# Forgetting-attention key bias: the per-head cumulative rows are formed in one small product and spread to all partitions through a DRAM round trip

A Trainium2 kernel in raw Bass, reviewed for correctness before it was run.

## The reference

~~~python
import math
import jax, jax.numpy as jnp
from jax import lax
import numpy as np
D_MODEL = 1024
BATCH = 1
SEQ = 256
DEPTH = 4
HEAD_DIM = 128
N_HEADS = D_MODEL // HEAD_DIM
N_DIFF_HEADS = D_MODEL // (2 * HEAD_DIM)
D_FF = 2816
ROPE_THETA = 500000.0
ROT_DIM = HEAD_DIM // 4
Q_BLOCK = 128
N_MIXERS = 3
EPS = 1e-6
NEG = -1e30
SB_NEG = -1e4
N_SB = (DEPTH + 2) // 3
N_DIFF = (DEPTH + 1) // 3
N_FOX = DEPTH // 3
kernel_name = "hybrid_sb_diff_fox_macaron"
F32 = jnp.float32
def rms_norm(x, g):
    xf = x.astype(F32)
    y = xf * lax.rsqrt(jnp.mean(xf * xf, axis=-1, keepdims=True) + EPS)
    return (y * g.astype(F32)).astype(x.dtype)
def swiglu(x, w_gate, w_up, w_down):
    return (jax.nn.silu(x @ w_gate) * (x @ w_up)) @ w_down
def partial_rope(x, pos):
    half = ROT_DIM // 2
    inv = ROPE_THETA ** (-jnp.arange(half, dtype=F32) * 2.0 / ROT_DIM)
    ang = pos.astype(F32)[:, None] * inv[None, :]
    cos = jnp.cos(ang)[None, :, None, :]
    sin = jnp.sin(ang)[None, :, None, :]
    xr = x[..., :ROT_DIM].astype(F32)
    x1, x2 = xr[..., :half], xr[..., half:]
    rot = jnp.concatenate([x1 * cos - x2 * sin, x2 * cos + x1 * sin], axis=-1).astype(x.dtype)
    return jnp.concatenate([rot, x[..., ROT_DIM:]], axis=-1)
def to_heads(t, n_heads):
    B, S, W = t.shape
    return t.reshape(B, S, n_heads, W // n_heads).transpose(0, 2, 1, 3)
def from_heads(t):
    B, H, S, d = t.shape
    return t.transpose(0, 2, 1, 3).reshape(B, S, H * d)
def block_mask(i, n_keys, strict):
    qpos = i * Q_BLOCK + jnp.arange(Q_BLOCK)
    kpos = jnp.arange(n_keys)
    if strict:
        return kpos[None, :] < qpos[:, None]
    return kpos[None, :] <= qpos[:, None]
def rev_excl_cumsum(a, n_kb):
    a4 = a.reshape(*a.shape[:-1], n_kb, Q_BLOCK)
    ar = jnp.arange(Q_BLOCK)
    upper = (ar[None, :] > ar[:, None]).astype(F32)
    within = jnp.einsum('...nc,dc->...nd', a4, upper)
    br = jnp.arange(n_kb)
    upper_b = (br[None, :] > br[:, None]).astype(F32)
    later_blocks = jnp.einsum('...n,mn->...m', jnp.sum(a4, axis=-1), upper_b)
    return (within + later_blocks[..., None]).reshape(a.shape)
def stick_breaking_attention(q, k, v):
    S = q.shape[2]
    scale = HEAD_DIM ** -0.5
    outs = []
    for i in range(S // Q_BLOCK):
        n_keys = (i + 1) * Q_BLOCK
        qb = q[:, :, i * Q_BLOCK:n_keys]
        z = jnp.einsum('bhqd,bhkd->bhqk', qb, k[:, :, :n_keys], preferred_element_type=F32) * scale
        z = jnp.where(block_mask(i, n_keys, strict=True), z, SB_NEG)
        log_one_minus = jax.nn.log_sigmoid(-z)
        w = jnp.exp(z + log_one_minus + rev_excl_cumsum(log_one_minus, i + 1))
        outs.append(jnp.einsum('bhqk,bhkd->bhqd', w.astype(v.dtype), v[:, :, :n_keys]))
    return jnp.concatenate(outs, axis=2)
def differential_attention(q, k, v, lam):
    B, H2, S, _ = q.shape
    Hd = H2 // 2
    scale = HEAD_DIM ** -0.5
    outs = []
    for i in range(S // Q_BLOCK):
        n_keys = (i + 1) * Q_BLOCK
        qb = q[:, :, i * Q_BLOCK:n_keys]
        s = jnp.einsum('bhqd,bhkd->bhqk', qb, k[:, :, :n_keys], preferred_element_type=F32) * scale
        s = jnp.where(block_mask(i, n_keys, strict=False), s, NEG)
        p = jax.nn.softmax(s, axis=-1).reshape(B, Hd, 2, Q_BLOCK, n_keys)
        a = p[:, :, 0] - lam * p[:, :, 1]
        outs.append(jnp.einsum('bhqk,bhkd->bhqd', a.astype(v.dtype), v[:, :, :n_keys]))
    return jnp.concatenate(outs, axis=2)
def forgetting_attention(q, k, v, log_f):
    S = q.shape[2]
    scale = HEAD_DIM ** -0.5
    c = jnp.cumsum(log_f.astype(F32), axis=-1)
    outs = []
    for i in range(S // Q_BLOCK):
        n_keys = (i + 1) * Q_BLOCK
        qb = q[:, :, i * Q_BLOCK:n_keys]
        s = jnp.einsum('bhqd,bhkd->bhqk', qb, k[:, :, :n_keys], preferred_element_type=F32) * scale
        s = s + c[:, :, i * Q_BLOCK:n_keys, None] - c[:, :, None, :n_keys]
        s = jnp.where(block_mask(i, n_keys, strict=False), s, NEG)
        p = jax.nn.softmax(s, axis=-1)
        outs.append(jnp.einsum('bhqk,bhkd->bhqd', p.astype(v.dtype), v[:, :, :n_keys]))
    return jnp.concatenate(outs, axis=2)
def setup_inputs(seed: int = 0) -> dict:
    key = jax.random.key(seed)
    ks = jax.random.split(key, 13)
    D, F = D_MODEL, D_FF
    x = jax.random.normal(ks[0], (BATCH, SEQ, D), F32)
    norm_g = 1.0 + 0.02 * jax.random.normal(ks[1], (DEPTH, 3, D), F32)
    final_g = 1.0 + 0.02 * jax.random.normal(ks[2], (D,), F32)
    ffn_w_gate = jax.random.normal(ks[3], (DEPTH, 2, D, F), F32) * D ** -0.5
    ffn_w_up = jax.random.normal(ks[4], (DEPTH, 2, D, F), F32) * D ** -0.5
    ffn_w_down = jax.random.normal(ks[5], (DEPTH, 2, F, D), F32) * F ** -0.5
    w_qkv = jax.random.normal(ks[6], (DEPTH, D, 3 * D), F32) * D ** -0.5
    w_o = jax.random.normal(ks[7], (DEPTH, D, D), F32) * D ** -0.5
    diff_lambda = 0.1 * jax.random.normal(ks[8], (N_DIFF, 4, HEAD_DIM), F32)
    diff_subln_g = 1.0 + 0.02 * jax.random.normal(ks[9], (N_DIFF, 2 * HEAD_DIM), F32)
    fox_w_f = jax.random.normal(ks[10], (N_FOX, D, N_HEADS), F32) * 0.5 * D ** -0.5
    fox_b_f = 2.0 + 0.1 * jax.random.normal(ks[11], (N_FOX, N_HEADS), F32)
    return {"x": x, "norm_g": norm_g, "final_g": final_g,
            "ffn_w_gate": ffn_w_gate, "ffn_w_up": ffn_w_up, "ffn_w_down": ffn_w_down,
            "w_qkv": w_qkv, "w_o": w_o,
            "diff_lambda": diff_lambda, "diff_subln_g": diff_subln_g,
            "fox_w_f": fox_w_f, "fox_b_f": fox_b_f}
def reference(x, norm_g, final_g, ffn_w_gate, ffn_w_up, ffn_w_down, w_qkv, w_o,
              diff_lambda, diff_subln_g, fox_w_f, fox_b_f):
    S = x.shape[1]
    pos = jnp.arange(S)
    for i in range(DEPTH):
        kind = i % N_MIXERS
        j = i // N_MIXERS
        x = x + 0.5 * swiglu(rms_norm(x, norm_g[i, 0]), ffn_w_gate[i, 0], ffn_w_up[i, 0], ffn_w_down[i, 0])
        h = rms_norm(x, norm_g[i, 1])
        q, k, v = jnp.split(h @ w_qkv[i], 3, axis=-1)
        if kind == 0:
            mix = from_heads(stick_breaking_attention(
                to_heads(q, N_HEADS), to_heads(k, N_HEADS), to_heads(v, N_HEADS)))
        elif kind == 1:
            B_, S_, _ = q.shape
            qh = partial_rope(q.reshape(B_, S_, 2 * N_DIFF_HEADS, HEAD_DIM), pos).transpose(0, 2, 1, 3)
            kh = partial_rope(k.reshape(B_, S_, 2 * N_DIFF_HEADS, HEAD_DIM), pos).transpose(0, 2, 1, 3)
            vh = to_heads(v, N_DIFF_HEADS)
            lam_init = 0.8 - 0.6 * math.exp(-0.3 * i)
            lp = diff_lambda[j].astype(F32)
            lam = jnp.exp(jnp.sum(lp[0] * lp[1])) - jnp.exp(jnp.sum(lp[2] * lp[3])) + lam_init
            o = differential_attention(qh, kh, vh, lam)
            o = rms_norm(o, diff_subln_g[j]) * (1.0 - lam_init)
            mix = from_heads(o)
        else:
            log_f = jax.nn.log_sigmoid((h @ fox_w_f[j] + fox_b_f[j]).astype(F32))
            mix = from_heads(forgetting_attention(
                to_heads(q, N_HEADS), to_heads(k, N_HEADS), to_heads(v, N_HEADS),
                log_f.transpose(0, 2, 1)))
        x = x + mix @ w_o[i]
        x = x + 0.5 * swiglu(rms_norm(x, norm_g[i, 2]), ffn_w_gate[i, 1], ffn_w_up[i, 1], ffn_w_down[i, 1])
    return rms_norm(x, final_g)
_drawn_inputs = setup_inputs
def setup_inputs(seed=0):
    import zlib
    import numpy as np
    out = dict(_drawn_inputs(seed))
    spreads = {}
    factors = {'final_g': 7.805, 'diff_subln_g': 14.876, 'fox_b_f': 31.064, 'fox_w_f': 8.0}
    for name, (base, spread) in spreads.items():
        noise = np.random.default_rng([zlib.crc32(name.encode()), seed]).standard_normal(out[name].shape)
        drawn = base * np.exp(spread * noise) if base else spread * noise
        out[name] = __import__('jax').numpy.asarray(drawn.astype(out[name].dtype))
    for name, factor in factors.items():
        out[name] = (out[name] * factor).astype(out[name].dtype)
    return out
~~~

## The kernel before

This version passed the check below.

Parts that the change does not touch are left out, as marked.

~~~python
import math
from contextlib import ExitStack
import numpy as np
import concourse.bass as bass
from concourse import mybir
F32 = mybir.dt.float32
F32R = mybir.dt.float32r
ALU = mybir.AluOpType
ACT = mybir.ActivationFunctionType
AX_X = mybir.AxisListType.X
P = 128
D, T, FF, DEPTH = 1024, 256, 2816, 4
HD = 128
DT = D // P
TB = T // P
COLS = 256
CHUNK = DT * COLS
HALF = CHUNK // 2
UNITS = FF // COLS
SEVEN = 2, 5, 8
PLAIN = [s for s in range(UNITS) if s not in SEVEN and s - 1 not in SEVEN]
PAIRS = D // COLS
FFN_CHUNKS = 3 * UNITS + 3 * len(SEVEN)
ATT_CHUNKS = 4 * PAIRS
CHUNKS = DEPTH * (2 * FFN_CHUNKS + ATT_CHUNKS)
NORMS = 3 * DEPTH + 1
V_BANK = 2, 3, 2, 0
APART = 1, 2, 0, 3
BANKS = 4
HALF_D = D // 2
FIRST_KS = DT // 2
EARLY_LOADS = 20
CONSTS = 6
IDLE_TURNS = 20
IDLE_BETWEEN = 8
RAW = 4
DMA_SCRATCH = 8192
RING = 6
SCALE = HD ** -0.5
EPS = 1e-6
NEG = -1e30
TRI = T + P
ROWS = slice(0, P), slice(P, TRI)
STICK, DIFF, FOX = range(3)
KINDS = [i % 3 for i in range(DEPTH)]
LAM_INIT = 0.8 - 0.6 * math.exp(-0.3 * KINDS.index(DIFF))
ROT = 32
C_ONES, C_IDENT, C_LATER, C_CUM = 0, 128, 256, 384
C_STRICT_T, C_CAUSAL, C_COS, C_SIN = 640, 1024, 1408, 1664
C_END = 1920
HALVES_SWAPPED = [(i + ROT // 2) % ROT for i in range(ROT)]
ATT_ORDER = ([("v", 0), ("v", 1), ("q", 0), ("k", 0), ("v", 2), ("v", 3), ("q", 1), ("k", 1)]
             + [x for j in range(2, PAIRS) for x in (("q", j), ("k", j), ("o", j - 2))]
             + [("o", PAIRS - 2), ("o", PAIRS - 1)])
FORMS = "t1", "t3", "t2", "t4"
PARTS = "b11", "t1", "t2", "b21", "t3", "t4", "b22"
PAIR_ORDER = *PARTS[:5], "down", *PARTS[5:]
# ... lines 58 to 69 left out
FFN_ORDER = ffn_order()
# ... lines 71 to 99 left out
SUMS, EXTRA = RAW, RAW + 1
# ... lines 101 to 128 left out
USES, LOADS = plan()
def trunk(nc, stream, x_in, gains, consts, lam_in, subln_in, wf_in, bf_in, final_in, out):
    with ExitStack() as ctx:
        def sb(name, shape, dt=F32):
            return ctx.enter_context(nc.sbuf_tensor(name, shape, dt))
        def sem(name):
            return ctx.enter_context(nc.semaphore(name))
        with ExitStack() as attention_ctx:
            v = attention_ctx.enter_context(nc.sbuf_tensor("v", [P, TB, D], F32))
            q_t = attention_ctx.enter_context(nc.sbuf_tensor("q_t", [P, 2, T], F32))
            k_t = attention_ctx.enter_context(nc.sbuf_tensor("k_t", [P, 2, T], F32))
            w_t = attention_ctx.enter_context(nc.sbuf_tensor("w_t", [P, 2, TRI], F32))
            r_diag = attention_ctx.enter_context(nc.sbuf_tensor("r_diag", [P, T], F32))
# ... lines 142 to 149 left out
        with ExitStack() as form_ctx:
            scratch_r = form_ctx.enter_context(nc.sbuf_tensor("scratch_r", [P, 4, 2 * TRI], F32R))
            wide_r = form_ctx.enter_context(nc.sbuf_tensor("wide_r", [P, DT * TRI], F32R))
# ... lines 153 to 156 left out
        with ExitStack() as cst_ctx:
            cst_r = cst_ctx.enter_context(nc.sbuf_tensor("cst_r", [P, C_END], F32R))
# ... lines 159 to 184 left out
        acc = ctx.enter_context(nc.psum_tensor("acc", [P, 4, 512], F32))
        work = ctx.enter_context(nc.psum_tensor("work", [P, 4, 512], F32))
# ... lines 187 to 210 left out
        v_psum, v_ready = sem("v_psum"), sem("v_ready")
        qk_psum, qk_ready = sem("qk_psum"), sem("qk_ready")
        rope_in = sem("rope_in")
        scores_psum = sem("scores_psum")
        scores_ready = sem("scores_ready")
        exp_ready = sem("exp_ready")
        mix_in = sem("mix_in")
        later_ready, stick_ready, stick_hi_ready = sem("later_ready"), sem("stick_ready"), sem("stick_hi_ready")
        mixed_psum = sem("mixed_psum")
        logw_ready = sem("logw_ready")
        first_w_ready, w_ready = sem("first_w_ready"), sem("w_ready")
        pv_psum = sem("pv_psum")
        raw_half_loaded, hi_half_ready, lo_half_ready = sem("raw_half_loaded"), sem("hi_half_ready"), sem("lo_half_ready")
        osq_ready, ovar_psum, ovar_ready, or_ready, on_ready = (
            sem("osq_ready"), sem("ovar_psum"), sem("ovar_ready"), sem("or_ready"), sem("on_ready"))
        mix_hi_ready, mix_ready = sem("mix_hi_ready"), sem("mix_ready")
        lam_in_ready, lam_psum, lam_exp, lam_ready = sem("lam_prod"), sem("lam_psum"), sem("lam_exp"), sem("lam_ready")
        wf_hi_ready, wf_ready = sem("wf_hi_ready"), sem("wf_ready")
        f_psum, f_ready, f_ln, logf_ready = sem("f_psum"), sem("f_ready"), sem("f_ln"), sem("logf_ready")
        cum_psum, lf_wide_ready, bias_psum, bias_ready = (
            sem("cum_psum"), sem("lf_wide_ready"), sem("bias_psum"), sem("bias_ready"))
        const_ready, idle_ready = sem("const_ready"), sem("idle_ready")
        dve_step, act_step = sem("dve_step"), sem("act_step")
        acc_early, x_early, r_apart_ready = sem("acc_early"), sem("x_early"), sem("r_apart_ready")
        y_ready, stored = sem("y_ready"), sem("stored")
        last_gained_ready, last_ready = sem("last_gained_ready"), sem("last_ready")
        ones = cst[:, C_ONES:C_ONES + P]
        ident = cst[:, C_IDENT:C_IDENT + P]
        later = cst_r[:, C_LATER:C_LATER + P]
        cum = cst[:, C_CUM:C_CUM + 2 * P]
        strict_t = cst[:, C_STRICT_T:C_STRICT_T + TRI]
        causal = cst[:, C_CAUSAL:C_CAUSAL + TRI]
        cos = cst[0:ROT, C_COS:C_COS + T]
        sin = cst[0:ROT, C_SIN:C_SIN + T]
        xg_hi, xg_lo = xg[:, 0], xg[:, 1]
        wf_hi, wf_lo = wf_parts[:, :, 0:8], wf_parts[:, :, 8:16]
        wide_flat = wide[:].rearrange("p a b -> p (a b)")
        squares = [wide_flat[:, (BANKS + i) * HALF_D:(BANKS + i + 1) * HALF_D] for i in range(2)]
        attn = work[:, 2:4, 0:TRI]
        last_gained = wide_flat[:, 0:HALF_D]
        s_a, s_b, s_c = (scratch[:, i, :].rearrange("p (h c) -> p h c", h=2) for i in range(3))
        s_c_lo, s_c_hi = (scratch_r[:, i, :].rearrange("p (h c) -> p h c", h=2) for i in (1, 3))
        head_out = scratch[:, 3, 0:2 * T]
        first_part, second_part, first_sum = (scratch[:, i, 0:2 * T] for i in range(3))
        h_first, h_sb = ([scratch[:, i, tb * COLS:(tb + 1) * COLS] for tb in range(TB)] for i in (0, 3))
        lf_wide = scratch[:].rearrange("p a b -> p (a b)")[:, 0:8 * T].rearrange("p (h b n) -> p h b n", h=8, b=TB)
        both = lambda a: a.unsqueeze(1).broadcast_to([a.shape[0], 2, a.shape[1]])
        flat = lambda a: a.rearrange("p a b -> p (a b)")
        halves = lambda ap: ap.rearrange("p (h t) -> p h t", h=2)
        def raw_at(place):
            return raw[:, place, :] if place < RAW else extra[:, place - RAW, :]
        def token_sum(i):
            return wide_flat[:, i * HALF_D:(i + 1) * HALF_D]
        S1, S2, S3, S4 = 1, 0, 4, 2
        def token_hi(i):
            if i in (S1, S2):
                at = 0 if i == S1 else 2
                return scratch_r[:, at:at + 2, 2 * T:2 * TRI]
            at = 5 if i == S3 else 3
            return wide_r[:, at * HALF_D:(at + 1) * HALF_D]
        def token_part(i, k):
# ... lines 272 to 372 left out
        def _(act):
# ... lines 374 to 469 left out
            def attention(layer, n, c0, _, kind):
                first = layer * PAIRS
                kind = KINDS[layer]
                def values(j):
                    split_to(c0 + ATT_ORDER.index(("v", j)) + 3)
                    act.wait_ge(v_psum, first + j + 1)
                    if j == 0:
# ... lines 477 to 482 left out
                values(1)
                if layer == 0:
                    act.wait_ge(lam_psum, 1)
                    nc.scalar.activation(lam_e[:], work[:, 3, 0:2], ACT.Exp).then_inc(lam_exp, 1)
                if layer == 0:
                    act.wait_ge(const_loaded, 16 * CONSTS)
                    nc.scalar.activation(wf_hi, wf[:], ACT.Copy).then_inc(wf_hi_ready, 1)
                    nc.scalar.activation(later, cst[:, C_LATER:C_LATER + P], ACT.Copy).then_inc(later_ready, 1)
                if kind == FOX:
                    act.wait_ge(f_ready, 1)
                    nc.scalar.activation(fg[:, 1], fg[:, 0], ACT.Abs).then_inc(act_step, 1)
                    own_step()
                    nc.scalar.activation(fg[:, 1], fg[:, 1], ACT.Exp, scale=-1.0).then_inc(act_step, 1)
                    own_step()
                    nc.scalar.activation(fg[:, 2], fg[:, 1], ACT.Ln, bias=1.0).then_inc(f_ln, 1)
                values(2)
                values(3)
                def weights(b):
                    if kind == STICK:
                        pair = KINDS[:layer].count(STICK) * PAIRS + b - first
                        act.wait_ge(logw_ready, 2 * pair + 1)
                        nc.scalar.activation(w_t[:, 0, :], s_b[:, 0, :], ACT.Exp).then_inc(first_w_ready, 1)
                        act.wait_ge(logw_ready, 2 * pair + 2)
                        nc.scalar.activation(w_t[:, 1, :], s_b[:, 1, :], ACT.Exp).then_inc(w_ready, 1)
                    else:
                        maps = 1 if kind == DIFF else 2
                        act.wait_ge(mixed_psum, b + 1)
                        nc.scalar.activation(w_t[:, 0:maps], attn[:, 0:maps], ACT.Copy).then_inc(w_ready, 1)
                def mix(b):
                    act.wait_ge(pv_psum, b + 1)
                    slot = 2 * (b % 2)
# ... lines 514 to 517 left out
                    if b == first + PAIRS - 1:
# ... lines 519 to 522 left out
                        act.wait_ge(mix_ready, b + 1)
                        nc.scalar.activation(scratch[:, 2, 0:2 * T], work[:, 0, :], ACT.Square).then_inc(osq_ready, 1)
                        return
                    nc.scalar.activation(head_out, work[:, 0, :], ACT.Copy)
                    nc.scalar.activation(scratch[:, 2, 0:2 * T], work[:, 0, :], ACT.Square).then_inc(osq_ready, 1)
                def sub_norm(b):
                    act.wait_ge(ovar_ready, b - first + 1)
                    nc.scalar.activation(scratch[:, 2, 0:T], scratch[:, 2, 0:T], ACT.Ln).then_inc(act_step, 1)
                    own_step()
                    nc.scalar.activation(scratch[:, 2, 0:T], scratch[:, 2, 0:T], ACT.Exp, scale=-0.5).then_inc(or_ready, 1)
                def sub_norm_split(b):
                    slot = 2 * (b % 2)
# ... lines 535 to 622 left out
        def _(dve):
            split = [0]
            own = [0]
            def done(ins):
                own[0] += 1
                ins.then_inc(dve_step, 1)
                dve.wait_ge(dve_step, own[0])
            def lo(c):
                place = USES[c][3]
                dve.wait_ge(hi_ready, c + 1)
                nc.vector.tensor_tensor(w_lo[:, c % RING, :], raw_at(place), w_hi[:, c % RING, :].bitcast(F32),
                                        ALU.subtract).then_inc(lo_ready, 1)
            def form(what, q):
                no, j = USES[q][1:3]
# ... lines 637 to 656 left out
            def first_lo(half):
                if half == 0:
                    dve.wait_ge(hi_half_ready, 1)
                    nc.vector.tensor_tensor(w_lo[:, 0, 0:HALF], raw[:, 0, 0:HALF], w_hi[:, 0, 0:HALF].bitcast(F32),
                                            ALU.subtract).then_inc(lo_half_ready, 1)
                else:
                    dve.wait_ge(hi_ready, 1)
                    nc.vector.tensor_tensor(w_lo[:, 0, HALF:], raw[:, 0, HALF:], w_hi[:, 0, HALF:].bitcast(F32),
                                            ALU.subtract).then_inc(lo_ready, 1)
                    split[0] = 1
            def split_to(c):
# ... lines 668 to 683 left out
            def ffn(layer, n, c0, _, f):
                def hidden_lo(s):
                    u = f * UNITS + s
                    dve.wait_ge(h_hi_ready, u + 1)
                    nc.vector.tensor_tensor(m_lo[:, u % 2 * 2:u % 2 * 2 + 2, :], halves(hidden_bank(s)),
                                            m_hi[:, u % 2 * 2:u % 2 * 2 + 2, :].bitcast(F32),
                                            ALU.subtract).then_inc(h_split, 1)
                def early_token_sums():
                    nc.vector.tensor_tensor(token_sum(S3), token_sum(0), token_sum(1), ALU.subtract).then_inc(token_sums_ready, 1)
                    nc.vector.tensor_tensor(token_sum(S1), token_sum(1), token_sum(3), ALU.add).then_inc(token_sums_ready, 1)
                def late_token_sums():
                    dve.wait_ge(token_sums_ready, BANKS * f + 2)
                    nc.vector.tensor_tensor(token_sum(S2), token_sum(S1), token_sum(0), ALU.subtract).then_inc(token_sums_ready, 1)
                    dve.wait_ge(token_sums_ready, BANKS * f + 3)
                    nc.vector.tensor_tensor(token_sum(S4), token_sum(2), token_sum(S2), ALU.subtract).then_inc(token_sums_ready, 1)
                if n == 0:
                    norm_mean(0)
# ... lines 701 to 705 left out
                def token_sums_lo(parts):
                    for i in parts:
# ... lines 708 to 710 left out
                        if which in (S1, S2):
                            value, low = halves(value), halves(low)
                        nc.vector.tensor_tensor(low, value, high.bitcast(F32), ALU.subtract).then_inc(token_lo_ready, 1)
                def gated(s, tb):
                    dve.wait_ge(silu_ready, (f * len(PLAIN) + PLAIN.index(s)) * TB + tb + 1)
                    nc.vector.scalar_tensor_tensor(out=hidden_source(s)[tb], in0=unit_bank(s, tb)[:, COLS:2 * COLS],
                                                   scalar=r_col[:, tb:tb + 1], in1=hidden_source(s)[tb], op0=ALU.mult,
                                                   op1=ALU.mult).then_inc(h_ready, 1)
                def hidden_of(s, i, place, tb):
                    dve.wait_ge(pair_silu_ready, 4 * (f * len(SEVEN) + SEVEN.index(s)) + i)
                    nc.vector.scalar_tensor_tensor(out=place[:, 0:COLS], in0=place[:, COLS:2 * COLS],
                                                   scalar=r_col[:, tb:tb + 1], in1=place[:, 0:COLS], op0=ALU.mult,
                                                   op1=ALU.mult).then_inc(pair_h_ready, 1)
                def plain_step(s):
                    if s == 0:
# ... lines 726 to 761 left out
                def pair_step(s):
# ... lines 763 to 780 left out
                    nc.vector.scalar_tensor_tensor(out=pair_h[:], in0=work[:, 1, COLS:2 * COLS], scalar=r_col[:, 1:2],
                                                   in1=pair_h[:], op0=ALU.mult, op1=ALU.mult).then_inc(pair_h_ready, 1)
                    split_to(q + 10)
                    summed(3, first_sum, 7, 3)
# ... lines 785 to 792 left out
            def attention(layer, n, c0, _, kind):
# ... lines 794 to 803 left out
                if layer == 0:
                    lp = lam_q[:].rearrange("p (a b) -> p a b", b=2)
                    nc.vector.tensor_tensor(lam_p[:], lp[:, :, 0], lp[:, :, 1], ALU.mult).then_inc(lam_in_ready, 1)
                if layer == 0:
                    dve.wait_ge(wf_hi_ready, 1)
                    nc.vector.tensor_tensor(wf_lo, wf[:], wf_hi.bitcast(F32), ALU.subtract).then_inc(wf_ready, 1)
                if kind == DIFF:
                    nc.vector.tensor_scalar(subln_s[:], subln[:], 1.0 - LAM_INIT, None, ALU.mult)
                    dve.wait_ge(lam_exp, 1)
                    done(nc.vector.tensor_tensor(lam[:, 0:1], lam_e[:, 0:1], lam_e[:, 1:2], ALU.subtract))
                    done(nc.vector.tensor_scalar(lam[:, 1:2], lam[:, 0:1], LAM_INIT, None, ALU.add))
                if kind == FOX:
                    dve.wait_ge(f_psum, 1)
                    for tb in range(TB):
                        ins = nc.vector.scalar_tensor_tensor(
                            out=fg[:, 1, tb, :], in0=work[:, 1, tb * 16 + 8:tb * 16 + 16], scalar=r_col[:, tb:tb + 1],
                            in1=bf[:], op0=ALU.mult, op1=ALU.add)
                    done(ins)
                    for tb in range(TB):
                        ins = nc.vector.scalar_tensor_tensor(
                            out=fg[:, 0, tb, :], in0=work[:, 1, tb * 16:tb * 16 + 8], scalar=r_col[:, tb:tb + 1],
                            in1=fg[:, 1, tb, :], op0=ALU.mult, op1=ALU.add)
                    ins.then_inc(f_ready, 1)
                    dve.wait_ge(f_ln, 1)
                    nc.vector.scalar_tensor_tensor(out=flat(fg[:, 3]), in0=flat(fg[:, 0]), scalar=0.0,
                                                   in1=flat(fg[:, 2]), op0=ALU.min,
                                                   op1=ALU.subtract).then_inc(logf_ready, 1)
                dve.wait_ge(r_row_ready, layer + 1)
                def forget_cums():
                    dve.wait_ge(cum_psum, 1)
                    nc.vector.tensor_copy(flat(cum_col[:]), work[:, 3, 0:2 * 8])
                    for head in range(2 * PAIRS):
                        for tb in range(TB):
                            ins = nc.vector.tensor_scalar(lf_wide[:, head, tb, :], ones, fg[:, 3, tb, head:head + 1],
                                                          None, ALU.mult)
                    ins.then_inc(lf_wide_ready, 1)
                def forget_bias():
                    for pair in range(PAIRS):
                        dve.wait_ge(bias_psum, pair + 1)
                        for h in range(2):
                            bank = work[:, 1 if pair % 2 else 3, h * T:(h + 1) * T]
                            head = 2 * pair + h
                            nc.vector.tensor_tensor(wide[:, head, 0:P], causal[:, 0:P], bank[:, 0:P], ALU.subtract)
                            ins = nc.vector.tensor_tensor(wide[:, head, P:TRI], causal[:, P:TRI], bank, ALU.subtract)
                        ins.then_inc(bias_ready, 1)
                    dve.wait_ge(bias_ready, PAIRS)
                def scale_qk(dst, bank, count, scale):
                    dve.wait_ge(qk_psum, count)
                    nc.vector.scalar_tensor_tensor(out=dst[:], in0=halves(work[:, bank, :]), scalar=scale,
                                                   in1=both(r_row[:]), op0=ALU.mult,
                                                   op1=ALU.mult).then_inc(rope_in if kind == DIFF else qk_ready, 1)
                def rotate(dst, k):
                    turned = wide[0:ROT, 0:2, 0:T]
                    dve.wait_ge(rope_in, k)
                    done(nc.vector.stream_shuffle(turned, dst[0:ROT], HALVES_SWAPPED))
                    nc.vector.tensor_tensor(dst[0:ROT], dst[0:ROT], both(cos), ALU.mult)
                    done(nc.vector.tensor_tensor(turned, turned, both(sin), ALU.mult))
                    nc.vector.tensor_tensor(dst[0:ROT], dst[0:ROT], turned, ALU.add).then_inc(qk_ready, 1)
                def log_weights(b):
                    dve.wait_ge(mixed_psum, b + 1)
                    for h in range(2):
                        nc.vector.tensor_tensor(s_b[:, h, :], s_a[:, h, :], attn[:, h, :],
                                                ALU.subtract).then_inc(logw_ready, 1)
                def mix(b):
                    slot = 2 * (b % 2)
                    dve.wait_ge(mix_hi_ready, b + 1)
                    nc.vector.tensor_tensor(m_lo[:, slot:slot + 2, :], halves(work[:, 0, :]),
                                            m_hi[:, slot:slot + 2, :].bitcast(F32),
                                            ALU.subtract).then_inc(mix_ready, 1)
                def sub_norm_mean(b):
                    dve.wait_ge(ovar_psum, b - first + 1)
                    nc.vector.tensor_scalar(scratch[:, 2, 0:T], work[:, 3, 0:T], 1.0 / COLS, EPS, ALU.mult,
                                            ALU.add).then_inc(ovar_ready, 1)
                def sub_norm(b):
                    dve.wait_ge(or_ready, b - first + 1)
                    nc.vector.tensor_tensor(halves(head_out), halves(head_out), both(scratch[:, 2, 0:T]),
                                            ALU.mult).then_inc(on_ready, 1)
                def sub_norm_split(b):
                    slot = 2 * (b % 2)
# ... lines 883 to 908 left out
                def mask(a):
# ... lines 910 to 925 left out
                    done(ins)
                    nc.vector.tensor_scalar(neg_max[:], row_max[:], -1.0, None, ALU.mult).then_inc(scores_ready, 1)
                def normalise(a):
                    dve.wait_ge(exp_ready, a + 1)
                    if kind == STICK:
                        nc.vector.scalar_tensor_tensor(out=s_c, in0=s_a, scalar=0.0, in1=s_c, op0=ALU.max,
                                                       op1=ALU.add).then_inc(stick_ready, 1)
                        dve.wait_ge(stick_hi_ready, KINDS[:layer].count(STICK) * PAIRS + a - first + 1)
                        nc.vector.tensor_tensor(s_c_lo, s_c, s_c_hi.bitcast(F32), ALU.subtract).then_inc(mix_in, 1)
                        return
                    done(nc.vector.reciprocal(row_inv[:], row_sum[:]))
# ... lines 937 to 1006 left out
            def update(n, i, scale):
                bank = banks_of(n)[i]
                dve.wait_ge(acc_ready, BANKS * (n - 1) + i + 1)
                if n == 3 * KINDS.index(DIFF) + 2:
                    dve.wait_ge(r_apart_ready, 1)
                    dve.wait_ge(x_early, i + 1)
                    nc.vector.scalar_tensor_tensor(out=x_part(bank), in0=work[:, APART[i], :],
                                                   scalar=r_apart[:, bank % TB:bank % TB + 1], in1=x_part(bank),
                                                   op0=ALU.mult, op1=ALU.add).then_inc(x_updated, 1)
                    return
                nc.vector.scalar_tensor_tensor(out=x_part(bank), in0=acc[:, bank, :], scalar=scale, in1=x_part(bank),
                                               op0=ALU.mult, op1=ALU.add).then_inc(x_updated, 1)
            def gained(n, bank):
                by_row = gain[:, n, bank // TB * FIRST_KS:(bank // TB + 1) * FIRST_KS]
                dve.wait_ge(turned_psum, BANKS * n + bank + 1)
                nc.vector.tensor_tensor(turned_gained(bank), turned(bank),
                                        by_row.unsqueeze(2).broadcast_to([P, FIRST_KS, P]),
                                        ALU.mult).then_inc(turned_ready, 1)
            def gained_lo(n, bank):
                dve.wait_ge(xg_hi_ready, BANKS * n + bank + 1)
                nc.vector.tensor_tensor(xg_part(xg_lo, bank), turned_gained(bank), xg_part(xg_hi, bank).bitcast(F32),
                                        ALU.subtract).then_inc(xg_ready, 1)
            def next_input(n, scale):
                if n == 0:
# ... lines 1031 to 1073 left out
            def final_output(tb, half):
                dve.wait_ge(r_col_ready, NORMS + tb)
                part = x_part(TB * half + tb)
                nc.vector.scalar_tensor_tensor(out=part, in0=part, scalar=r_col[:, tb:tb + 1],
                                               in1=final_gain[:, half * HALF_D:(half + 1) * HALF_D],
                                               op0=ALU.mult, op1=ALU.mult).then_inc(y_ready, 1)
            def final_gained():
                dve.wait_ge(x_updated, BANKS * (NORMS - 1))
                nc.vector.tensor_tensor(last_gained, x_part(3), final_gain[:, HALF_D:], ALU.mult).then_inc(last_gained_ready, 1)
            dve.wait_ge(gain_loaded, 16)
            next_input(0, 1.0)
# ... lines 1085 to 1088 left out
        def _(pe):
            def product(dst, a_hi, a_lo, b_hi, b_lo, start, stop, skip=False):
                nc.tensor.matmul(dst, a_hi, b_hi, start=start, stop=False, skip_group_check=skip)
                nc.tensor.matmul(dst, a_hi, b_lo, start=False, stop=False, skip_group_check=skip)
                return nc.tensor.matmul(dst, a_lo, b_hi, start=False, stop=stop, skip_group_check=skip)
            def project(dst, c, col, between=None):
                for k in range(DT):
                    if between is not None and k == DT // 2:
# ... lines 1097 to 1099 left out
                return ins
            def contract_bank(c, slot, bank, first, last, dst=None):
                dst = acc[:, bank, :] if dst is None else dst
                tokens = slice(bank % TB * P, (bank % TB + 1) * P)
# ... lines 1104 to 1113 left out
            def contract_last(c, slot, n):
                for i, bank in enumerate(banks_of(n)):
                    contract_bank(c, slot, bank, False, True).then_inc(acc_ready, 1)
                    if 0 < i < BANKS - 1 and n < NORMS - 1:
                        turn_part(n, i - 1)
# ... lines 1119 to 1126 left out
            def norm_row(layer):
                pe.wait_ge(r_diag_ready, layer + 1)
                nc.tensor.matmul(acc[:, 1, 0:T], ones, r_diag[:], start=True, stop=True).then_inc(r_row_psum, 1)
            def ffn(layer, n, c0, _, f):
                def gate_up(u, tb, c, ks):
# ... lines 1132 to 1288 left out
            def attention(layer, n, c0, _, kind):
# ... lines 1290 to 1315 left out
                def lambda_sums():
                    pe.wait_ge(lam_in_ready, 1)
                    nc.tensor.matmul(work[:, 3, 0:2], ones, lam_p[:], start=True, stop=True).then_inc(lam_psum, 1)
                def forget_logit(tb, k):
                    tokens = slice(tb * P, (tb + 1) * P)
                    at = tb * 16
                    nc.tensor.matmul(work[:, 1, at:at + 16], xg_hi[:, k, tokens], wf_parts[:, k, :], start=k == 0,
                                     stop=False, skip_group_check=True)
                    ins = nc.tensor.matmul(work[:, 1, at:at + 8], xg_lo[:, k, tokens], wf_hi[:, k, :], start=False,
                                           stop=k == DT - 1, skip_group_check=True)
                    if tb == TB - 1 and k == DT - 1:
                        ins.then_inc(f_psum, 1)
                def head_projection(c, bank, h, between=None):
                    pe.wait_ge(lo_ready, c + 1)
                    ins = project(work[:, bank, h * T:(h + 1) * T], c, h * P, between)
                    if h:
                        ins.then_inc(qk_psum, 1)
                def forget_cums():
                    pe.wait_ge(logf_ready, 1)
                    nc.tensor.matmul(work[:, 3, 0:8], cum[:, 0:P], fg[:, 3, 0, :], start=True, stop=True)
                    nc.tensor.matmul(work[:, 3, 8:16], ones, fg[:, 3, 0, :], start=True, stop=False)
                    nc.tensor.matmul(work[:, 3, 8:16], cum[:, 0:P], fg[:, 3, 1, :], start=False,
                                     stop=True).then_inc(cum_psum, 1)
                def forget_bias(pairs):
                    pe.wait_ge(lf_wide_ready, 1)
                    for pair in pairs:
                        if pair == 1:
                            pe.wait_ge(qk_ready, 2 * first + 2)
                        if pair >= 2:
                            pe.wait_ge(bias_ready, pair - 1)
                        for h in range(2):
                            bank, head = work[:, 1 if pair % 2 else 3, h * T:(h + 1) * T], 2 * pair + h
                            nc.tensor.matmul(bank, lf_wide[:, head, 0, :], cum, start=True, stop=True)
                            ins = nc.tensor.matmul(bank[:, P:T], lf_wide[:, head, 1, :], cum[:, 0:P], start=False,
                                                   stop=True, skip_group_check=True)
                        ins.then_inc(bias_psum, 1)
                def scores(a):
                    pe.wait_ge(qk_ready, 2 * a + 2)
                    for h in range(2):
                        if kind == DIFF and h and a > first:
                            pe.wait_ge(ovar_ready, a - first)
                        q, k, bank = q_t[:, h, :], k_t[:, h, :], work[:, 2 + h, :]
                        if kind == STICK:
                            nc.tensor.matmul(bank[:, 0:T], k[:, 0:P], q, start=True, stop=True)
                            ins = nc.tensor.matmul(bank[:, T:TRI], k[:, P:T], q[:, P:T], start=True, stop=True)
                        else:
                            nc.tensor.matmul(bank[:, 0:P], q[:, 0:P], k[:, 0:P], start=True, stop=True)
                            ins = nc.tensor.matmul(bank[:, P:TRI], q[:, P:T], k, start=True, stop=True)
                    ins.then_inc(scores_psum, 1)
                def mixed(b):
                    if b == 0:
                        pe.wait_ge(later_ready, 1)
                    pe.wait_ge(mix_in, b + 1)
                    for h in range(1 if kind == DIFF else 2):
                        bank = work[:, 2 + h, :]
                        if kind == STICK:
                            nc.tensor.matmul(bank[:, 0:TRI], later, s_c_hi[:, h, :], start=True, stop=False,
                                             skip_group_check=True)
                            nc.tensor.matmul(bank[:, 0:TRI], later, s_c_lo[:, h, :], start=False, stop=True,
                                             skip_group_check=True)
                            ins = nc.tensor.matmul(bank[:, P:T], ones, s_c[:, h, T:TRI], start=False, stop=True,
                                                   skip_group_check=True)
# ... lines 1378 to 1436 left out
                for j in range(PAIRS):
                    a, b = first + j, first + j - 1
                    c = c0 + ATT_ORDER.index(("q", j))
                    if j == 1:
                        pe.wait_ge(v_ready, first + PAIRS)
                    if j >= 2:
                        pe.wait_ge(osq_ready, j - 1) if kind == DIFF else pe.wait_ge(mix_ready, b)
                    if not (kind == DIFF and j == 2):
                        head_projection(c, 0, 0)
                    if j == 0:
                        pe.wait_ge(v_ready, first + 2)
                        norm_row(layer)
                    head_projection(c, 0, 1)
                    if kind == FOX and j == 0:
                        pe.wait_ge(f_ready, 1)
                    if kind == FOX and j == 1:
                        pe.wait_ge(bias_ready, PAIRS)
                    head_projection(c + 1, 1, 0)
                    if j == 0 and kind == FOX:
                        forget_cums()
                    if j == 0 and layer == 0:
                        lambda_sums()
                    if j and (kind != DIFF or j == 1):
                        mixed(b)
                    def first_values():
                        pe.wait_ge(rope_in, 2 * j + 1)
                        weighted_values(b)
                    between = None if kind != DIFF or j == 0 else first_values if j == 1 else lambda: mixed(b)
                    head_projection(c + 1, 1, 1, between)
                    if j == 0:
                        values((2,))
                        if kind == FOX:
                            forget_bias((0, 1))
                        pe.wait_ge(qk_ready, 2 * a + 1)
                        values((3,))
                        if kind == FOX:
                            forget_bias((2, 3))
                            pe.wait_ge(bias_ready, 3)
                        if layer == 0:
                            pe.wait_ge(lam_exp, 1)
                        pe.wait_ge(v_ready, first + 3)
                        scores(a)
                        continue
                    if kind != DIFF or j > 1:
                        if kind == DIFF:
                            pe.wait_ge(rope_in, 2 * j + 1)
                        else:
                            pe.wait_ge(qk_ready, 2 * a + 1)
                        weighted_values(b)
                    if kind == DIFF and j == 1:
                        output_squares(1)
                        head_projection(c0 + ATT_ORDER.index(("q", 2)), 0, 0)
                    elif kind == DIFF:
                        output(j - 2, (0,))
# ... lines 1491 to 1512 left out
def kernel(x, norm_g, final_g, ffn_w_gate, ffn_w_up, ffn_w_down, w_qkv, w_o,
# ... lines 1514 to 1556 left out
    args = [nc.dram_tensor(f"{name}_dram", arr.shape, F32, kind="ExternalInput").ap() for name, arr in arrays.items()]
    out = nc.dram_tensor("out_dram", (P, TB, D), F32, kind="ExternalOutput").ap()
# ... lines 1559 to 1562 left out
~~~

## The change

In the forgetting-attention layer, every query row needs the cumulative log forget gate of each key, for eight heads. The earlier code widened the log gates to 128 columns per head and ran two matmuls per head, so that each PSUM bank held the row already repeated on all partitions. The new code computes the eight rows once as an [8, 256] product in PSUM bank 3 and copies them to SBUF. It then stores them to an internal DRAM tensor and loads them back with a partition broadcast, so that two wide subtractions build the causal bias for all heads. This removes sixteen vector multiplies, sixteen wide matmuls and the bank hand-offs between TensorE and VectorE.

~~~diff
--- before.py
+++ after.py
@@ -226,10 +226,10 @@
         mix_hi_ready, mix_ready = sem("mix_hi_ready"), sem("mix_ready")
         lam_in_ready, lam_psum, lam_exp, lam_ready = sem("lam_prod"), sem("lam_psum"), sem("lam_exp"), sem("lam_ready")
         wf_hi_ready, wf_ready = sem("wf_hi_ready"), sem("wf_ready")
         f_psum, f_ready, f_ln, logf_ready = sem("f_psum"), sem("f_ready"), sem("f_ln"), sem("logf_ready")
-        cum_psum, lf_wide_ready, bias_psum, bias_ready = (
-            sem("cum_psum"), sem("lf_wide_ready"), sem("bias_psum"), sem("bias_ready"))
+        cum_psum, cum_rows_ready = sem("cum_psum"), sem("cum_rows_ready")
+        cum_stored, cum_loaded = sem("cum_stored"), sem("cum_loaded")
         const_ready, idle_ready = sem("const_ready"), sem("idle_ready")
         dve_step, act_step = sem("dve_step"), sem("act_step")
         acc_early, x_early, r_apart_ready = sem("acc_early"), sem("x_early"), sem("r_apart_ready")
         y_ready, stored = sem("y_ready"), sem("stored")
@@ -252,9 +252,12 @@
         s_c_lo, s_c_hi = (scratch_r[:, i, :].rearrange("p (h c) -> p h c", h=2) for i in (1, 3))
         head_out = scratch[:, 3, 0:2 * T]
         first_part, second_part, first_sum = (scratch[:, i, 0:2 * T] for i in range(3))
         h_first, h_sb = ([scratch[:, i, tb * COLS:(tb + 1) * COLS] for tb in range(TB)] for i in (0, 3))
-        lf_wide = scratch[:].rearrange("p a b -> p (a b)")[:, 0:8 * T].rearrange("p (h b n) -> p h b n", h=8, b=TB)
+        scratch_flat = scratch[:].rearrange("p a b -> p (a b)")
+        cum_wide = scratch_flat[:, 0:8 * T].rearrange("p (h t) -> p h t", h=8)
+        cum_rows = scratch_flat[0:8, 8 * T:9 * T]
+        cum_dram = nc.dram_tensor("cum_rows", (8, T), F32, kind="Internal").ap()
         both = lambda a: a.unsqueeze(1).broadcast_to([a.shape[0], 2, a.shape[1]])
         flat = lambda a: a.rearrange("p a b -> p (a b)")
         halves = lambda ap: ap.rearrange("p (h t) -> p h t", h=2)
         def raw_at(place):
@@ -494,8 +497,13 @@
                     own_step()
                     nc.scalar.activation(fg[:, 1], fg[:, 1], ACT.Exp, scale=-1.0).then_inc(act_step, 1)
                     own_step()
                     nc.scalar.activation(fg[:, 2], fg[:, 1], ACT.Ln, bias=1.0).then_inc(f_ln, 1)
+                    split_to(c0 + ATT_ORDER.index(("v", 2)) + 3)
+                    act.wait_ge(cum_rows_ready, 1)
+                    act.dma_start(cum_dram, cum_rows).then_inc(cum_stored, 16)
+                    act.wait_ge(cum_stored, 16)
+                    act.dma_start(cum_wide, cum_dram.unsqueeze(0).broadcast_to([P, 2 * PAIRS, T])).then_inc(cum_loaded, 16)
                 values(2)
                 values(3)
                 def weights(b):
                     if kind == STICK:
@@ -831,23 +839,14 @@
                 dve.wait_ge(r_row_ready, layer + 1)
                 def forget_cums():
                     dve.wait_ge(cum_psum, 1)
                     nc.vector.tensor_copy(flat(cum_col[:]), work[:, 3, 0:2 * 8])
-                    for head in range(2 * PAIRS):
-                        for tb in range(TB):
-                            ins = nc.vector.tensor_scalar(lf_wide[:, head, tb, :], ones, fg[:, 3, tb, head:head + 1],
-                                                          None, ALU.mult)
-                    ins.then_inc(lf_wide_ready, 1)
+                    nc.vector.tensor_copy(cum_rows, work[0:8, 3, 2 * 8:2 * 8 + T]).then_inc(cum_rows_ready, 1)
                 def forget_bias():
-                    for pair in range(PAIRS):
-                        dve.wait_ge(bias_psum, pair + 1)
-                        for h in range(2):
-                            bank = work[:, 1 if pair % 2 else 3, h * T:(h + 1) * T]
-                            head = 2 * pair + h
-                            nc.vector.tensor_tensor(wide[:, head, 0:P], causal[:, 0:P], bank[:, 0:P], ALU.subtract)
-                            ins = nc.vector.tensor_tensor(wide[:, head, P:TRI], causal[:, P:TRI], bank, ALU.subtract)
-                        ins.then_inc(bias_ready, 1)
-                    dve.wait_ge(bias_ready, PAIRS)
+                    by_head = lambda a: a.unsqueeze(1).broadcast_to([P, 2 * PAIRS, a.shape[1]])
+                    dve.wait_ge(cum_loaded, 16)
+                    nc.vector.tensor_tensor(wide[:, :, 0:P], by_head(causal[:, 0:P]), cum_wide[:, :, 0:P], ALU.subtract)
+                    done(nc.vector.tensor_tensor(wide[:, :, P:TRI], by_head(causal[:, P:TRI]), cum_wide, ALU.subtract))
                 def scale_qk(dst, bank, count, scale):
                     dve.wait_ge(qk_psum, count)
                     nc.vector.scalar_tensor_tensor(out=dst[:], in0=halves(work[:, bank, :]), scalar=scale,
                                                    in1=both(r_row[:]), op0=ALU.mult,
@@ -1333,23 +1332,12 @@
                 def forget_cums():
                     pe.wait_ge(logf_ready, 1)
                     nc.tensor.matmul(work[:, 3, 0:8], cum[:, 0:P], fg[:, 3, 0, :], start=True, stop=True)
                     nc.tensor.matmul(work[:, 3, 8:16], ones, fg[:, 3, 0, :], start=True, stop=False)
-                    nc.tensor.matmul(work[:, 3, 8:16], cum[:, 0:P], fg[:, 3, 1, :], start=False,
-                                     stop=True).then_inc(cum_psum, 1)
-                def forget_bias(pairs):
-                    pe.wait_ge(lf_wide_ready, 1)
-                    for pair in pairs:
-                        if pair == 1:
-                            pe.wait_ge(qk_ready, 2 * first + 2)
-                        if pair >= 2:
-                            pe.wait_ge(bias_ready, pair - 1)
-                        for h in range(2):
-                            bank, head = work[:, 1 if pair % 2 else 3, h * T:(h + 1) * T], 2 * pair + h
-                            nc.tensor.matmul(bank, lf_wide[:, head, 0, :], cum, start=True, stop=True)
-                            ins = nc.tensor.matmul(bank[:, P:T], lf_wide[:, head, 1, :], cum[:, 0:P], start=False,
-                                                   stop=True, skip_group_check=True)
-                        ins.then_inc(bias_psum, 1)
+                    nc.tensor.matmul(work[:, 3, 8:16], cum[:, 0:P], fg[:, 3, 1, :], start=False, stop=True)
+                    nc.tensor.matmul(work[0:8, 3, 16:16 + T], fg[:, 3, 0, :], cum, start=True, stop=True)
+                    nc.tensor.matmul(work[0:8, 3, 16 + P:16 + T], fg[:, 3, 1, :], cum[:, 0:P], start=False, stop=True,
+                                     skip_group_check=True).then_inc(cum_psum, 1)
                 def scores(a):
                     pe.wait_ge(qk_ready, 2 * a + 2)
                     for h in range(2):
                         if kind == DIFF and h and a > first:
@@ -1448,10 +1436,8 @@
                         norm_row(layer)
                     head_projection(c, 0, 1)
                     if kind == FOX and j == 0:
                         pe.wait_ge(f_ready, 1)
-                    if kind == FOX and j == 1:
-                        pe.wait_ge(bias_ready, PAIRS)
                     head_projection(c + 1, 1, 0)
                     if j == 0 and kind == FOX:
                         forget_cums()
                     if j == 0 and layer == 0:
@@ -1464,15 +1450,12 @@
                     between = None if kind != DIFF or j == 0 else first_values if j == 1 else lambda: mixed(b)
                     head_projection(c + 1, 1, 1, between)
                     if j == 0:
                         values((2,))
-                        if kind == FOX:
-                            forget_bias((0, 1))
                         pe.wait_ge(qk_ready, 2 * a + 1)
                         values((3,))
                         if kind == FOX:
-                            forget_bias((2, 3))
-                            pe.wait_ge(bias_ready, 3)
+                            pe.wait_ge(cum_rows_ready, 1)
                         if layer == 0:
                             pe.wait_ge(lam_exp, 1)
                         pe.wait_ge(v_ready, first + 3)
                         scores(a)
~~~

## The check

The check is the build for the chip, then a run in the instruction-level simulator with its race detector on. The run must end, and the outputs must be finite and agree with the reference within bounds. The ways it can end:

A. it passes
B. a data race: two accesses to the same memory (SBUF, PSUM or DRAM) that nothing orders, a PSUM bank conflict among them
C. a semaphore race: a wait that different increments can meet, or an increment or clear that is not ordered with a wait and can change what the wait sees
D. deadlock or hang: instructions wait on each other for ever, whether the build finds the cycle, the simulator stops, or the run times out
E. NaN or inf turns up in an output or on the way
F. wrong values: finite, but they differ from the reference by more than the check allows
G. a read of memory that was never written or still holds another tile's data, or an access out of bounds
H. the build refuses the kernel: no space, an operand or instruction that the hardware rules do not allow, or a check of the builder such as low-precision accumulation
I. the chip stops the program with an error

## The review, before the run

**Product and layout.** `fg[:, 3, 0, :]` is [128, 8] and `cum` is [128, 256], so the result is [8, 256] with one head per partition. The second matmul adds block 1 with `cum[:, 0:P]` into columns 144:272, which is tokens 128..255. That is the sum the old code formed per head. The matmul pattern is also the old one: `start=True, stop=True`, then `start=False` with `skip_group_check=True`. The new `start=True` clears written-bits in quadrant 0 of bank 3, but both earlier groups in columns 0:16 are closed by then. Clearing bits leaves data in place (the Trainium skill, "PSUM — Partial Sum Buffer").

**PSUM bank 3.**
- The earlier reader is ACT's `values(1)`, covered by `pe.wait_ge(v_ready, first + 2)`.
- DVE reads only after `cum_psum`, which now sits on the last of the five matmuls.
- While DVE reads, PE writes bank 1 (second half of k), bank 2 (value 2) and bank 0 (value 3).
- `scores(a)` next writes bank 3, after `pe.wait_ge(cum_rows_ready, 1)`. That increment is on the second DVE copy, so the `cum_col` copy before it is also done.

**PSUM bank 1.** The bias no longer uses it, so the removed `bias_ready` wait at j == 1 protects nothing now. The k read of pair 0 is covered by `qk_ready, 2 * a + 2` in `scores`.

**Scratch.** One slot is 2*TRI = 768 columns, 3072 in all. `cum_wide` takes 0:2048 and `cum_rows` takes 2048:2304 on partitions 0:8, so they are disjoint and inside the tensor. The new `cum_rows` bytes overlap `token_hi(S2)` (slot 2, columns 512:768). Those feed-forward reads precede the residual update, the norm and the projections behind `cum_psum`. The broadcast load is issued after ACT waits on `cum_rows_ready`, so it inherits that order. The next writer of slot 0 is the DVE mask, after the `done(...)` in `forget_bias`.

**DRAM.** The store increments `cum_stored` by 16, and ACT waits for 16 before issuing the load. DVE waits `cum_loaded` at 16. Each semaphore has one increment event in the whole run, because there is one FOX layer. Three semaphores go and three come.

**Same-engine visibility.** `cum_col` is read later as a DVE scalar. The path `cum_rows_ready` → ACT → DMA → `cum_loaded` → DVE orders it. `wide` is fenced by `done`, and its first half completes earlier in the same queue.

**Shapes.** `wide[:, :, 0:P]` is [128, 8, 128] and `wide[:, :, P:TRI]` is [128, 8, 256]. Both match `by_head(causal...)` and `cum_wide`. The DMA sides are both [128, 8, 256], with a zero-step source, and a source may repeat. All of it stays fp32, so numerics are unchanged.

**Deadlock: the place that deserves the least trust.** ACT now blocks on `cum_rows_ready` before `values(2)`.
- Reaching it needs PE through q0 h0, `norm_row`, q0 h1 and k0 h0, that is, chunks c0+2 and c0+3. ACT has split those by the end of `values(1)`, which goes to c0+4.
- PE's `v_ready, first + 2` needs only values 0 and 1.
- `logf_ready` follows `f_ln`, which ACT has already issued.
- If DVE splits ahead before `forget_cums`, it needs ACT's high parts. The added `split_to` reaches c0+7, the point old `values(2)` reached before its own wait. Ring slot reuse there (c0+6 on c0, c0+7 on c0+1) needs only values 0 and 1 projected.
- A hang needs DVE to ask for chunk c0+8 before `forget_cums`. Formerly that would have stalled it until value 2 was projected, which is unlikely in a tuned order.
- `r_row` cannot be produced by ACT after `values(3)`. The old code would then have hung, since PE's value 3 waits on `qk_ready`.

PE's `values((2,))` and `values((3,))` do not depend on the DMA, and ACT resumes once the store lands.

**Build.** An internal DRAM tensor and DMA from the ACT queue are ordinary. `unsqueeze(0)` on a DRAM pattern is an API use not seen elsewhere in the shown code.

Chances: A 85%, B 4%, C 1%, D 5%, E 1%, F 1%, G 1%, H 2%, I 0%.

Forecast: A

## The result

The version passed the check. It also gave the right result on a Trainium2 chip.

## Why

The run ended without a race, a hang or a wrong value, and the chip agreed. No earlier try and no run with a part removed is shown, so each slip below is reasoned from the code and not run.

**The DRAM round trip.** ACT waits `cum_rows_ready`, stores, then executes `act.wait_ge(cum_stored, 16)` before the broadcast load. DVE reads `cum_wide` only after `dve.wait_ge(cum_loaded, 16)`. The middle wait is what orders the load after the store. The Trainium skill, "DMA: Bandwidth & Descriptors", states that two DMAs on one queue are not ordered, and that only the full count of 16 means all data has landed. Without that wait, or with a smaller count, the load could read rows not yet written.

**The product in bank 3.** The matmul into columns 16:272 has `start=True`. The next one adds block 1 into columns 144:272 with `start=False`. Had it used `start=True`, columns 144:272 would hold block 1 alone and the later keys would lose the sum of the first block. The first `start=True` also clears written-bits for columns 0:16 in quadrant 0. That is harmless because the group on columns 8:16 has already received its last matmul. Placed between that group's two matmuls, it would have made the second overwrite the first on partitions 0:32.

**Bank 3 hand-offs.** `cum_psum` moved to the last of the five matmuls. Left on the third, DVE could have read the bank while PE still wrote it. On the way back, `cum_rows_ready` sits on the second DVE copy and PE waits for it before `scores(a)`, which writes bank 3 again. So both copies are finished by then.

**The new wait on ACT.** In ACT's code, `act.wait_ge(cum_rows_ready, 1)` comes after the increment of `f_ln` and before `values(2)`. In PE's code, `forget_cums()` comes after the first half of k and before `values((2,))`. PE therefore reaches `cum_psum` without needing ACT's copy of value 2. It needs chunks c0+2 and c0+3, which lie within the split target of `values(1)`, c0+4. The added `split_to` keeps the split target at the point `values(2)` would have reached. Had PE's product stood after a wait for `v_ready, first + 3`, PE would have waited for ACT's later `values(2)`, while ACT stood earlier at `cum_rows_ready`: a deadlock.

**Scratch.** `cum_wide` ends at column 2048 and `cum_rows` starts there, inside 3072 columns. The two do not overlap, so the load does not write over the rows.

**One event each.** `KINDS` is 0, 1, 2, 0, so the FOX layer occurs once and the fixed waits of 1 and 16 are each met by the increments of one instruction.

**Not settled by the printed code.** The call sites of DVE's `forget_cums` and `forget_bias`, the `split_to` bodies, the increments of `v_ready` and the producer of `r_row` are left out. That their order is free of a cycle follows from the passing run. Whether the change is faster is not shown.

## On a chip

A simulator pass is not a run on silicon: the Trainium skill, "VectorE: DVE Perf Modes", reports that a [P, 1] scalar operand read straight after the Vector instruction that wrote it can be stale without a semaphore. Here `cum_rows_ready` sits on the Vector copy after the `cum_col` copy, and it leads through ACT to `cum_loaded`, which DVE waits on in `forget_bias`. The lines that read `cum_col` are left out, so it is not shown that they come after this wait; the chip run gave the right result.

## The review in hindsight

The forecast was right. The deciding step was the trace of ACT's new wait: PE reaches `cum_psum` through chunks c0+2 and c0+3 and `v_ready, first + 2`, none of which needs `values(2)`. The chain of `cum_stored` and `cum_loaded` closed the other main risk.

Two steps were weaker than they read. "The old code would then have hung, since PE's value 3 waits on `qk_ready`" rules out `r_row` being produced after `values(3)`. It does not rule out production inside `values(2)`. The old PE order issues `values((2,))` before its wait on `qk_ready`, so that wait alone would not have stopped the old version that way, while the new one would hang. ACT would be waiting for `cum_rows_ready` ahead of `values(2)`, and DVE for `r_row_ready` ahead of its copies.

"Unlikely in a tuned order" is likewise a guess about DVE's splits, not a line of code. Those lines are left out, and the passing run closes both points.

## What to carry to other kernels

When data goes out to DRAM and back, check for a wait on the store's full count of 16 before the load is issued, because sharing a queue does not order the two. When an engine gains a new blocking wait, list everything the producer needs before its increment, and check that none of it comes later in the blocked engine's own code. When a product is added to a PSUM bank, check that no group there is still open at its `start=True`, and that the signal has moved to the last matmul.
